# A change to a kernel

A Trainium2 kernel in Tile. Each change is traced through the code before it is run; then its result is given, and at the end why.

## The inputs

From the reference program:

~~~python
D_MODEL = 1024
BATCH = 1
SEQ = 512
DEPTH = 2
HEAD_DIM = 64
MLA_HEADS = 6
MLA_NOPE = 64
MLA_ROPE = 32
MLA_V = 64
MLA_QK = MLA_NOPE + MLA_ROPE
Q_LORA = 256
KV_LORA = 128
SWA_HEADS = 6
SWA_KV_HEADS = 2
SWA_GROUP = SWA_HEADS // SWA_KV_HEADS
WINDOW = 128
SB_HEADS = 4
BLOCK = 128
NUM_BUCKETS = 32
MAX_DISTANCE = 128
D_FF = 2816
ROPE_THETA = 10000.0
EPS = 1e-6
MLA_WIDTH = MLA_HEADS * MLA_V
SWA_WIDTH = SWA_HEADS * HEAD_DIM
SB_WIDTH = SB_HEADS * HEAD_DIM
D_MIX = MLA_WIDTH + SWA_WIDTH + SB_WIDTH
IN_SIZES = (Q_LORA, KV_LORA, MLA_ROPE,
            SWA_HEADS * HEAD_DIM, SWA_KV_HEADS * HEAD_DIM, SWA_KV_HEADS * HEAD_DIM,
            3 * SB_HEADS * HEAD_DIM)
D_IN = Q_LORA + KV_LORA + MLA_ROPE + (SWA_HEADS + 2 * SWA_KV_HEADS) * HEAD_DIM + 3 * SB_HEADS * HEAD_DIM
GRID_W = 64
CTX_LEN = 256
D_MIX_2 = D_MODEL
ATT_W = D_MIX_2 // 2
N_HEADS = ATT_W // HEAD_DIM
N_KV_HEADS = 2
GQA_GROUP = N_HEADS // N_KV_HEADS
KV_W = N_KV_HEADS * HEAD_DIM
CONV_K = 31
def setup_inputs(seed=0):
    out = dict(first_inputs(seed))
    for name, value in second_inputs(seed + 1).items():
        if name != "x":
            out[name + "_2"] = value
    return out
def setup_inputs(seed=0):
    import zlib
    import numpy as np
    out = dict(_drawn_inputs(seed))
    spreads = {}
    factors = {'q_a_norm': 5.783,
     'mla_q_norm': 6.277,
     'mla_k_norm': 6.503,
     'swa_q_norm': 5.161,
     'swa_k_norm': 5.638,
     'sinks': 8.0,
     'ctx_2': 4.221,
     'b_ada_2': 5.412,
     'norm_g_2': 8.0,
     'attn_sink_2': 8.0,
     'conv_b_2': 8.0,
     'conv_ln_g_2': 8.0,
     'conv_ln_b_2': 8.0,
     'b_four_2': 8.0,
     'final_g_2': 2.735}
    for name, (base, spread) in spreads.items():
        noise = np.random.default_rng([zlib.crc32(name.encode()), seed]).standard_normal(out[name].shape)
        drawn = base * np.exp(spread * noise) if base else spread * noise
        out[name] = __import__('jax').numpy.asarray(drawn.astype(out[name].dtype))
    for name, factor in factors.items():
        out[name] = (out[name] * factor).astype(out[name].dtype)
    return out
~~~

## The kernel

This version passes the check below. Parts that the changes do not touch are left out, as marked.

~~~python
import math
from contextlib import ExitStack
import numpy as np
import concourse.bass as bass
import concourse.tile as tile
from concourse import mybir
from concourse._compat import with_exitstack
F32 = mybir.dt.float32
F32R = mybir.dt.float32r
BF16 = mybir.dt.bfloat16
I32 = mybir.dt.int32
AF = mybir.ActivationFunctionType
ALU = mybir.AluOpType
AX = mybir.AxisListType
PSUM = bass.MemoryType.PSUM
DRAM = bass.MemoryType.DRAM
L = 2
EPS = 1e-6
NEG = -1e30
SB = 10
NF = 22
WARM = (7, 8, 8)
TAGS = 'zbzb'
EARLY = ()
MIX = 'nb sp0 nb s0 s0 s0 sp1 s1 s1 na s1 na na na na na na s2 s2 la la s2 s3 s3 w0 p0 p0 p0 w0 s3 gs t0 t0 p1 w1 p1 w0 w0 t0 p2 p1 t0 w1 w1 t1 t0 t1 p2 t1 t1 p2 t1 w1 w2 w2 t2 t2 w2 w2 gw t2 t2 t2 gl'
BIAS_POOL = (4, 5)
BGF, BGD = 5, 3
LO_POOL = (2, 5)
PACEF = (5, 1)
PACEO = (5, 3)
FILL = (1, 0, 1, 0, 1, 0)
CV = (8, 8)
CTX_ORDER = (2, 3, -1, 1, 0)
CTX_CONV = 10
CTX_AT = 0
CTX_FILL = 1
CTX_FIRST = 8
GT = "bb"
CTX_AHEAD = 2
HALVES = ((0, 11), (11, 22))
LNEXP = "natural_log_exp_and_others"
SILU = "silu_and_others"
EXP = "exp_and_others"
SET_OF = ({AF.Ln: LNEXP, AF.Exp: LNEXP, AF.Silu: SILU, AF.Sin: SILU}, {AF.Ln: LNEXP, AF.Exp: EXP, AF.Tanh: EXP})
COLS, ROWS = {}, {}
def _reg(table, spec):
    o = 0
    for name, n in spec:
        table[name] = (o, n)
        o += n
    return o
NCOL = _reg(COLS, [
    ("b_mod", L * 72), ("norm_g", L * 24), ("qa", L * 2), ("kva", L), ("mq", L), ("mk", L),
    ("sq", L), ("sk", L), ("on", L * 8), ("b_ada", L * 24), ("ng2", L * 8), ("cvb", L * 2),
    ("lng", L * 2), ("lnb", L * 2), ("bf", L * 2), ("fg", 8), ("cvw", L * 62)])
NROW = _reg(ROWS, [
    ("sinks", L * 6), ("asink", L * 8), ("rel", 32 * 6), ("gq", L * 32), ("gk", L * 32),
    ("freq", 16)])
def bucket_starts():
    n = np.arange(1, 129).astype(np.float32)
    large = 16 + (np.log(n / np.float32(16)) / np.float32(math.log(8.0)) * np.float32(16)).astype(np.int32)
    large = np.minimum(large, 31)
    full = np.where(n < 16, n.astype(np.int32), large)
    return [float(n[np.argmax(full >= b)]) for b in range(1, 32)]
@with_exitstack
def body(ctx, tc, t, dbg):
    nc = tc.nc
    pool = lambda name, **kw: ctx.enter_context(tc.tile_pool(name=name, bufs=1, **kw))
# ... lines 69 to 74 left out
    def nm(s):
        uid[0] += 1
        return f"{s}_{uid[0]}"
    def bank(tag="b"):
        return pp.tile([128, 512], F32, tag=tag, bufs=4, name=nm(tag))
    def stg(n=512, dt=F32):
        return sp.tile([128, 512], dt, tag="s", bufs=SB, name=nm("s"))[:, 0:n]
    def four(s, tag="o", dt=F32):
        return op.tile([128, 1024], dt, tag=tag, bufs=3 if tag == "o" else 2, name=nm(s))
    def slot(i, dt=F32R, n=512):
        return ap_.tile([128, 512], dt, tag=f"a{i}", name=nm(f"a{i}"))[:, 0:n]
    def hslot(w, k, dt=F32R):
        return hp.tile([128, 512], dt, tag=f"h{w}{k}", name=nm(f"h{w}{k}"))
    def tiny(n):
        return cst.tile([128, 16], F32, tag="tiny", bufs=16, name=nm("tiny"))[:, 0:n]
    cur = {"block": 0, "set": None, "load": None, "ops": []}
    def order(after, before):
        tc.add_manual_dep(after, before.name, mybir.DependencyInfo(
            mybir.DependencyClass.NoSync, mybir.DependencyReason.DATA), reason="table set")
    def act(out, in_, func, want=None, **kw):
        want = want or SET_OF[cur["block"]].get(func)
        if want is None:
            return act_eng.activation(out, in_, func, **kw)
        if cur["set"] != want:
            ld = act_eng.preload_act_table_set(want)
            ld = getattr(ld, "ins", ld)
            for o in cur["ops"]:
                order(ld, o)
            cur.update(set=want, load=ld, ops=[])
        i = act_eng.activation(out, in_, func, **kw)
        i = getattr(i, "ins", i)
        order(i, cur["load"])
        cur["ops"].append(i)
        return i
    anchor = [None]
    def mark(i):
        anchor[0] = getattr(i, "ins", i)
    def behind(i):
        if anchor[0] is not None:
            order(i if isinstance(i, mybir.Instruction) else i.ins, anchor[0])
    def copy(out, in_, scale=1.0):
        return act_eng.activation(out, in_, AF.Copy, scale=scale)
    def tt(out, a, b, o, eng=None):
        return (eng or dve).tensor_tensor(out=out, in0=a, in1=b, op=o)
    def ts(out, a, s1, o1, s2=None, o2=None, eng=None):
        kw = {} if o2 is None else {"op1": o2}
        (eng or dve).tensor_scalar(out=out, in0=a, scalar1=s1, scalar2=s2, op0=o1, **kw)
    def stt(out, a, s, b, o0, o1, **kw):
        return dve.scalar_tensor_tensor(out=out, in0=a, scalar=s, in1=b, op0=o0, op1=o1, **kw)
    def f(x):
        return x.bitcast(F32)
    def split(hi, lo, src, scale=None, eng=None):
        if scale is None:
            copy(hi, src)
            tt(lo, src, f(hi), ALU.subtract, eng)
        else:
            copy(hi, src, scale)
            stt(lo, src, scale, f(hi), ALU.mult, ALU.subtract)
    def mm3(out, w, x, start, stop, **kw):
        (wh, wl), (xh, xl) = w, x
        pe.matmul(out, wh, xh, start=start, stop=False, **kw)
        pe.matmul(out, wh, xl, start=False, stop=False, **kw)
        lastmm[0] = pe.matmul(out, wl, xh, start=False, stop=stop, **kw)
    lastmm = [None]
    def warm(n):
        if lastmm[0] is None or not n:
            return
        a = getattr(lastmm[0], "ins", lastmm[0])
        ps = bank("z")
        for _ in range(n):
            i = pe.matmul(ps, identr, swm, start=True, stop=True)
            order(getattr(i, "ins", i), a)
    def cut(pair, *idx):
        return tuple(a[idx] for a in pair)
    def wload(src, parts, after=None, eng=dve):
        raw = wp.tile([128, 2048], F32, tag="raw", bufs=2, name=nm("raw"))
        n = parts[-1][1]
        ld = sync.dma_start(raw[:, 0:n], src)
        if after is not None:
            order(getattr(ld, "ins", ld), after)
        out = []
        for c0, c1 in parts:
            hi = wp.tile([128, 1024], F32R, tag="wh", bufs=3, name=nm("wh"))
            lo = wp.tile([128, 1024], F32R, tag="wl", bufs=3, name=nm("wl"))
            copy(hi[:, 0:c1 - c0], raw[:, c0:c1])
            tt(lo[:, 0:c1 - c0], raw[:, c0:c1], f(hi[:, 0:c1 - c0]), ALU.subtract, eng)
            out.append((hi, lo))
        return out
    def wjoin(srcs, n):
        out = [(wp.tile([128, 1024], F32R, tag="wh", bufs=3, name=nm("wh")),
                wp.tile([128, 1024], F32R, tag="wl", bufs=3, name=nm("wl")))
               for _ in range(-(-n * len(srcs) // 1024))]
        for i, src in enumerate(srcs):
            raw = wp.tile([128, 2048], F32, tag="raw", bufs=2, name=nm("raw"))
            sync.dma_start(raw[:, 0:n], src)
            a = i * n
            while a < (i + 1) * n:
                b = min(a // 1024 * 1024 + 1024, (i + 1) * n)
                hi, lo = cut(out[a // 1024], slice(None), slice(a % 1024, a % 1024 + b - a))
                split(hi, lo, raw[:, a - i * n:b - i * n], eng=gp)
                a = b
        return out
    def wload_slots(src, slots, eng):
        raw = wp.tile([128, 2048], F32, tag="raw", bufs=2, name=nm("raw"))
        sync.dma_start(raw, src)
        out = []
        for i in range(4):
            a = (slot(slots[2 * i]), slot(slots[2 * i + 1]))
            split(*a, raw[:, i * 512:(i + 1) * 512], eng=eng)
            out.append(a)
        return out
    cols = cst.tile([128, NCOL], F32, name="cols")
    sync.dma_start(cols, t["cols"])
    rows = cst.tile([128, NROW], F32, name="rows")
    sync.dma_start(rows, t["rows"].broadcast_to([128, NROW]))
    def col(name, i, n=1, p=128):
        o = COLS[name][0] + i
        return cols[0:p, o:o + n]
    def row(name, i, n):
        o = ROWS[name][0] + i
        return rows[:, o:o + n]
    nsinks = L * 14
    nrows = cst.tile([128, nsinks], F32, name="nrows")
    def nrow(name, i, n):
        o = ROWS[name][0] + i
        return nrows[:, o:o + n]
    def filled(name, n, v):
        a = cst.tile([128, n], F32, name=name)
        gp.memset(a, v)
        return a
    def rounded(name, a, n):
        r = cst.tile([128, n], F32R, name=name)
        gp.tensor_copy(r, a)
        return r
# ... lines 209 to 212 left out
    ident = cst.tile([128, 128], F32, name="ident")
# ... lines 214 to 227 left out
    swm = cst.tile([128, 512], F32R, name="swm")
    bef = cst.tile([128, 128], F32R, name="bef")
# ... lines 230 to 239 left out
    X = []
    for k in range(8):
        a = xp.tile([128, 512], F32, name=f"x{k}")
# ... lines 243 to 247 left out
    def load_c(name, tag):
        a = cst.tile([128, 1024], F32, tag="cbc", name=nm("c")) if tag == "cbc" else four("c")
        sync.dma_start(a, t[name].broadcast_to([128, 1024]))
        i = act(a, a, AF.Silu)
        behind(i)
        cs[name] = a
    modtiles = {}
    def modtile(l, j):
        if (l, j) not in modtiles:
            modtiles[l, j] = cst.tile([128, 8], F32, name=f"mod{l}_{j}")
        return modtiles[l, j]
    def mod_dots(src, pairs, tag="m"):
        raw = four("mraw", tag)
        sync.dma_start(raw, src)
        for n, (vec, dst) in enumerate(pairs):
            if n + 1 < len(pairs):
                o = sp.tile([128, 1024], BF16, tag="s", bufs=SB, name=nm("scr"))
            else:
                o = raw
            behind(stt(o, raw, 1.0, vec, ALU.mult, ALU.mult, accum_out=dst))
    load_c("c", "cbc")
    MOD = {}
    def mod1_gen(l, js):
        for j in js:
            r = modtile(l, j)
            for k in range(8):
                mod_dots(t["wmod"][l * 72 + j * 8 + k], [(cs["c"], r[:, k:k + 1])])
                if k == 7:
                    b = col("b_mod", l * 72 + j * 8, 8)
                    tt(r, r, b, ALU.add)
                    if j in (1, 4, 7):
                        stt(r, r, 1.0, col("norm_g", l * 24 + (j // 3) * 8, 8), ALU.add, ALU.mult)
                    elif j in (2, 8):
                        ts(r, r, 0.5, ALU.mult)
                    MOD[l, j] = r
                yield
    def mods_first(ks):
        if (0, 0) not in MOD:
            MOD[0, 0], MOD[0, 1] = modtile(0, 0), modtile(0, 1)
        sh, A = MOD[0, 0], MOD[0, 1]
        for k in ks:
            c = slice(k, k + 1)
            for j, r in enumerate((sh, A)):
                mod_dots(t["wmod"][j * 8 + k], [(cs["c"], r[:, c])], "om"[(2 * k + j) % 5 % 2])
                tt(r[:, c], r[:, c], col("b_mod", j * 8 + k), ALU.add)
            stt(A[:, c], A[:, c], 1.0, col("norm_g", k), ALU.add, ALU.mult)
    MOD2 = {}
    def mod2_gen(l):
        load_c("c2", "Vh")
        load_c("cc", "Vl")
        for j in range(3):
            vecs = ["c2"] if (l == 1 and j == 2) else ["c2", "cc"]
            rs = {v: cst.tile([128, 8], F32, name=f"ada{l}_{j}_{v}") for v in vecs}
            for k in range(8):
                mod_dots(t["wada"][l * 24 + j * 8 + k], [(cs[v], rs[v][:, k:k + 1]) for v in vecs])
                if k == 7:
                    for v in vecs:
                        tt(rs[v], rs[v], col("b_ada", l * 24 + j * 8, 8), ALU.add)
                        if j == 1:
                            stt(rs[v], rs[v], 1.0, col("ng2", l * 8, 8), ALU.add, ALU.mult)
                        MOD2[l, j, v] = rs[v]
                yield
    background = []
    def bg(n=1):
        for _ in range(n):
            while background:
                try:
                    next(background[0])
                    break
                except StopIteration:
                    background.pop(0)
    def run(gen):
        for _ in gen:
            pass
    def rsqrt(v, n):
        g = cst.tile([128, 16], I32, tag="tiny", bufs=16, name=nm("guess"))[:, 0:n]
        ts(g, v.bitcast(I32), 1, ALU.logical_shift_right)
        ts(g, g, -1.0, ALU.mult, 1597463007.0, ALU.add)
        y, z = g.bitcast(F32), tiny(n)
        for _ in range(3):
            stt(z, y, -0.5, y, ALU.mult, ALU.mult)
            tt(z, z, v, ALU.mult)
            stt(y, z, 1.5, y, ALU.add, ALU.mult)
        return y
    def rsqrt_ln(v, n):
        y, z = tiny(n), tiny(n)
        act(y, v, AF.Ln)
        act(y, y, AF.Exp, LNEXP, scale=-0.5)
        stt(z, y, -0.5, y, ALU.mult, ALU.mult)
        tt(z, z, v, ALU.mult)
        stt(y, z, 1.5, y, ALU.add, ALU.mult)
        return y
    def rsqrt_act(src, n, over):
        y, z, v = tiny(n), tiny(n), tiny(n)
        act(y, src, AF.Ln, scale=1.0 / over, bias=epsc)
        act(y, y, AF.Exp, LNEXP, scale=-0.5)
        ts(v, src, 1.0 / over, ALU.mult, EPS, ALU.add)
        stt(z, y, -0.5, y, ALU.mult, ALU.mult)
        tt(z, z, v, ALU.mult)
        stt(y, z, 1.5, y, ALU.add, ALU.mult)
        return y
    def colsum(tiles, n, fill=0):
        ps = bank("z")
        for m, a in enumerate(tiles):
            if m == len(tiles) - 1:
                warm(fill)
            for i in range(n // 128):
                lastmm[0] = pe.matmul(ps[:, i:i + 1], a[:, i * 128:(i + 1) * 128], one, start=m + i == 0,
                                      stop=True, skip_group_check=True)
        return ps[:, 0:n // 128]
    def squares(tiles, n, eng=gp):
        acc = None
        for i, a in enumerate(tiles):
            s = stg(n)
            act_eng.activation(s, a, AF.Square)
            if acc is None:
                acc = s
            elif i < len(tiles) - 1:
                tt(acc, acc, s, ALU.add, eng)
            else:
                return [acc, s]
        return [acc]
    def spread(cols_, n):
        pb = bank("z")[:, 0:n]
        for i in range(n // 128):
            lastmm[0] = pe.matmul(pb[:, i * 128:(i + 1) * 128], cols_[:, i:i + 1].to_broadcast([128, 128]),
                                  ident, start=True, stop=True)
        return pb
    def inv_rms(sq, n, over, ln=True, fill=(0, 0, 0)):
        if ln:
            r = rsqrt_act(colsum(sq, n, fill[0]), n // 128, over)
            warm(fill[1])
            r = spread(r, n)
            warm(fill[2])
            return r
        v = tiny(n // 128)
        ts(v, colsum(sq, n), 1.0 / over, ALU.mult, EPS, ALU.add)
        return spread(rsqrt(v, n // 128), n)
    def rms_cols(sq, n=512, over=1024, fill=0):
        return rsqrt_act(colsum(sq, n, fill), n // 128, over)
    def norm_mod(xs, n, A, sh, dst, sq=None, cols_=None):
        y = spread(cols_, n) if cols_ is not None else inv_rms(sq or squares(xs, n), n, 1024, fill=WARM)
        los = []
# ... lines 391 to 401 left out
    TH = (slice(0, 256), slice(256, 512))
    class Ending:
        def __init__(self, use):
            self.use = use
            self.done = None
        def early(self):
            self.acc = squares(X[0:6], 512)
        def half(self, c):
            sq = [a[:, c] for a in self.acc]
            for k in (6, 7):
                sq.append(stg(256))
                act_eng.activation(sq[-1], X[k][:, c], AF.Square)
            r = colsum(sq, 256)
            self.done = [lastmm[0]]
            y = spread(rsqrt_act(r, 2, 1024), 256)
            self.done.append(lastmm[0])
            self.use(y, c)
        def pace(self, d, i, at):
            if self.done and i == at[d]:
                a, b = (getattr(z, "ins", z) for z in (lastmm[0], self.done[d]))
                order(a, b)
    def modulated(A, sh):
        h = []
        def use(y, c):
            if not h:
                h.extend(h_tiles())
            los = []
            for k in range(8):
                u = stg(256)
                i = stt(u, X[k][:, c], A[:, k:k + 1], y, ALU.mult, ALU.mult)
                if k > 1:
                    order(getattr(i, "ins", i), los[k - 2])
                hi, lo = cut(h[k], slice(None), c)
                act_eng.activation(hi, u, AF.Identity, bias=sh[:, k:k + 1])
                if k in LO_POOL:
                    v = stg(256)
                    act_eng.activation(v, u, AF.Identity, bias=sh[:, k:k + 1])
                    tt(lo, v, f(hi), ALU.subtract, gp)
                else:
                    i = stt(lo, u, sh[:, k:k + 1], f(hi), ALU.add, ALU.subtract)
                los.append(getattr(i, "ins", i))
            mark(los[-1])
        return Ending(use), h
    def h_tiles():
        return [(hslot("h", k), hslot("l", k)) for k in range(8)]
    def gu_load(src, eng=dve):
        return [cut(a, slice(None), slice(i * 512, i * 512 + 512))
                for a in wload(src, [(0, 1024), (1024, 2048)], eng=eng) for i in range(2)]
    def ffn(l, gu, dn, js, ji, per_f, per_d, h=None, sq=None, first=(), side=None, ending=None):
        byhalf = h is not None
        if not byhalf:
            h = h_tiles()
            norm_mod(X, 512, MOD[l, js + 1], MOD[l, js], h, sq)
        def upd(d, ps, c=slice(None)):
            i = stt(X[d][:, c], ps, MOD[l, ji][:, d:d + 1], X[d][:, c], ALU.mult, ALU.add)
            mark(i)
        for half, (f0, f1) in enumerate(HALVES):
            acts = []
            for fi in range(f0, f1):
                w = first[fi] if fi < len(first) else gu_load(t[gu][l * NF + fi], gp if fi == 0 else dve)
                tag = "z" if fi == 2 and first else "b"
                pg, pu = bank(tag), bank(tag)
                for c in TH if byhalf and fi == 0 else (slice(0, 512),):
                    for k in range(8):
                        o = (k % 2) * 256
                        hk = cut(h[k], slice(None), c)
                        mm3(pg[:, c], cut(w[k // 2], slice(None), slice(o, o + 128)), hk, k == 0, k == 7)
                        mm3(pu[:, c], cut(w[k // 2], slice(None), slice(o + 128, o + 256)), hk, k == 0, k == 7)
                s = stg()
                act(s, pg, AF.Silu)
                mark(tt(s, s, pu, ALU.mult))
                i = fi - f0
                a = (slot(2 * i), slot(2 * i + 1))
                split(*a, s)
                acts.append(a)
                bg(per_f)
            n = f1 - f0
            for d in range(6 if half and ending else 8):
                w = wload(t[dn][l * 16 + half * 8 + d], [(0, 768), (768, n * 128)])
                ps = bank("z")
                for i in range(n):
                    j, c = (0, i * 128) if i < 6 else (1, (i - 6) * 128)
                    mm3(ps, cut(w[j], slice(None), slice(c, c + 128)), acts[i], i == 0, i == n - 1)
                if half and d >= CTX_AT and side:
                    side = None if next(side) else side
                upd(d, ps)
                bg(per_d)
        if ending:
            w = wjoin([t[dn][l * 16 + 14 + d] for d in range(2)], n * 128)
            ending.early()
            for c in TH:
                for d in range(2):
                    ps = bank()[:, 0:256]
                    for i in range(n):
                        o = (d * n + i) * 128
                        mm3(ps, cut(w[o // 1024], slice(None), slice(o % 1024, o % 1024 + 128)),
                            cut(acts[i], slice(None), c), i == 0, i == n - 1)
                        ending.pace(d, i, PACEF)
                    upd(6 + d, ps, c)
                ending.half(c)
    CT = cst.tile([128, 4, 16], F32, name="CT")
    ST = cst.tile([128, 4, 16], F32, name="ST")
    bias_d = dp.tile([3, 128, 1024], F32, name="bias_d")
    def positions():
# ... lines 506 to 509 left out
        pci = cst.tile([128, 4], I32, name="pci")
        sync.dma_start(pci, t["posc"])
        pc = cst.tile([128, 4], F32, name="pc")
# ... lines 513 to 543 left out
        return n
    def bias_gen():
        n = positions()
        accs = [four("bacc") for _ in range(3)]
        dl = stg(192).rearrange("p (b h) -> p b h", h=6)
        rel = row("rel", 0, 192).rearrange("p (b h) -> p b h", h=6)
        gp.tensor_copy(dl[:, 0], rel[:, 0])
        tt(dl[:, 1:32], rel[:, 1:32], rel[:, 0:31], ALU.subtract)
        nv = n.rearrange("p (n k) -> p n k", n=4)
        yield
        for b, thr in enumerate(bucket_starts()):
            g = stg()
            gv = g.rearrange("p (n k) -> p n k", n=4)
            ts(g, n, thr, ALU.is_ge)
            for p in range(3):
                av = accs[p].rearrange("p (i n k) -> p i n k", n=4, i=2)
                for i in range(2):
                    d = dl[:, b + 1, p * 2 + i:p * 2 + i + 1]
                    d0 = dl[:, 0, p * 2 + i:p * 2 + i + 1]
                    if p * 2 + i in BIAS_POOL:
                        if b == 0:
                            act_eng.activation(av[:, i], gv, AF.Identity, scale=d, bias=d0)
                        else:
                            m = stg()
                            copy(m, g, d)
                            tt(av[:, i], av[:, i], m.rearrange("p (n k) -> p n k", n=4), ALU.add, gp)
                    elif b == 0:
                        ts(av[:, i], gv, d, ALU.mult, dl[:, 0, p * 2 + i:p * 2 + i + 1], ALU.add)
                    else:
                        stt(av[:, i], gv, d, av[:, i], ALU.mult, ALU.add)
                yield
        for p in range(3):
            sync.dma_start(bias_d[p], accs[p])
        yield
    def proj_t(src, h, n, ntiles=2, tag="b", byhalf=False):
        wd = ntiles * 128
        w = wload(src, [(0, 4 * wd), (4 * wd, 8 * wd)])
        ps = [bank(tag)[:, 0:n] for _ in range(ntiles)]
        for th in TH if byhalf else (slice(0, n),):
            for k in range(8):
                for j in range(ntiles):
                    c = (k % 4) * wd + j * 128
                    mm3(ps[j][:, th], cut(w[k // 4], slice(None), slice(c, c + 128)),
                        cut(h[k], slice(None), th), k == 0, k == 7)
        return ps
    def proj_gen(src, h, n, done):
        w = wload(src, [(0, 1024), (1024, 2048)])
        ps = [bank()[:, 0:n] for _ in range(2)]
        for k in range(8):
            for j in range(2):
                c = (k % 4) * 256 + j * 128
                mm3(ps[j], cut(w[k // 4], slice(None), slice(c, c + 128)), h[k], k == 0, k == 7)
            if k % 2 and k < 7:
                yield
        done(ps)
        yield
    def proj_n(srcs, h, width, ntt):
        ps = [bank()[:, 0:width] for _ in range(ntt)]
        per = 8 // len(srcs)
        for s, src in enumerate(srcs):
            hf = per // 2
# ... lines 605 to 612 left out
    def headsum(dst, ps, nh, hd, scale=1.0):
        s = stg(nh * hd)
        act_eng.activation(s, ps, AF.Square, scale=scale)
        dve.tensor_reduce(out=dst, in_=s.rearrange("p (h d) -> p h d", h=nh), axis=AX.X, op=ALU.add)
    def bc(a, shape):
        while len(a.shape) < len(shape):
            a = a.unsqueeze(len(a.shape))
        return a.to_broadcast(shape)
    def vtile(p):
        v = tuple(vp.tile([128, 768], F32R, tag=f"V{g}{p}", name=nm(f"V{g}{p}")) for g in "hl")
        for a in v:
            gp.memset(f(a).rearrange("p (t x) -> p t x", x=192)[:, :, 64:128], 0.0)
        return tuple(a.rearrange("p (t x) -> p t x", x=192) for a in v)
    def v_evac(v, i, src, scale=None):
        sv = src.rearrange("p (j d) -> p j d", j=2)
        hi, lo = (a[:, i].rearrange("p (j d) -> p j d", d=64)[:, 0:3:2] for a in v)
        if scale is None:
            copy(hi, sv)
            tt(lo, sv, f(hi), ALU.subtract)
        else:
            copy(hi, sv, scale)
            stt(lo, sv, scale, f(hi), ALU.mult, ALU.subtract)
    def vhalf(v, i, r):
        return cut(v, slice(None), i, slice(r * 64, r * 64 + 128))
    def scale_rows(x, c):
        ts(x, x, c, ALU.mult, 0.0, ALU.add, eng=gp)
    def strict(a, o):
        gp.affine_select(out=a[:, o:o + 128], in_=a[:, o:o + 128], pattern=[[1, 128]],
                         compare_op=ALU.is_gt, fill=0.0, base=0, channel_multiplier=-1)
    def four_r(s):
        return four(s + "h", "o", F32R), four(s + "l", "m", F32R)
# ... lines 644 to 652 left out
        def store():
            big = four_r("sb")
            c = stg(512, F32R)
            return big, (c[:, 0:256], c[:, 256:512])
        def part(st, j, n):
            o = place[j][2]
            return cut(st[1], slice(None), slice(0, n)) if o is None else cut(st[0], slice(None), slice(o, o + n))
# ... lines 660 to 759 left out
    def latent_proj(l, g, w3, cq, ckv, skv, ekv, kper, v, qk):
        (wq, oq), (wkv, okv) = (((w3[o // 1024]), o % 1024) for o in (g * 640, g * 640 + 384))
        for hf in range(2):
            qkt = wp.tile([128, 1024], F32, tag="wh" if hf == 0 else "wl", bufs=3, name=nm("qk"))
# ... lines 764 to 808 left out
    def latent_turn(l, qk, slots):
        T = []
# ... lines 811 to 821 left out
    def latent_scores(q, k):
        big = wp.tile([128, 2048], F32, tag="raw", bufs=2, name=nm("E"))
        E = []
        for n in range(4):
            N = (n + 1) * 128
# ... lines 827 to 838 left out
    def latent_probs(E):
        big = four_r("pt")
        c = stg(512, F32R)
        P = []
# ... lines 843 to 851 left out
    def latent_out(P2, v, O):
        po = bank("z")
        for i in range(2):
            for j in range(4):
                mm3(po[:, j * 128:512], vhalf(v, j, i), P2[i][j], i + j == 0, i + j == 4)
        copy(O, po)
    CG, SG = {}, {}
    def rope(x, cg, sg, nh):
        n = 2 * nh * 32
        s = stg(2 * n)
        av, bv = (s[:, i * n:(i + 1) * n].rearrange("p (t h d) -> p t h d", t=2, h=nh) for i in range(2))
        wide = lambda z, n: z.unsqueeze(2).to_broadcast([128, 2, nh, n])
        tt(av, x, wide(cg, 32), ALU.mult, gp)
        tt(bv[:, :, :, 0:16], x[:, :, :, 16:32], wide(sg[:, :, 0:16], 16), ALU.mult, gp)
        tt(bv[:, :, :, 16:32], x[:, :, :, 0:16], wide(sg[:, :, 16:32], 16), ALU.mult, gp)
        tt(x, av, bv, ALU.add, gp)
    def rope_tables(l):
        for n in "qk":
            c = cst.tile([128, 4, 32], F32, tag=f"CG{n}", name=nm("CG"))
            s = cst.tile([128, 4, 32], F32, tag=f"SG{n}", name=nm("SG"))
            g = row("g" + n, l * 32, 32)
            for h in range(2):
                gh = g[:, h * 16:(h + 1) * 16].unsqueeze(1).to_broadcast([128, 4, 16])
                tt(c[:, :, h * 16:(h + 1) * 16], CT, gh, ALU.mult, gp)
                tt(s[:, :, (1 - h) * 16:(2 - h) * 16], ST, gh, ALU.mult, gp)
            ts(s[:, :, 0:16], s[:, :, 0:16], -1.0, ALU.mult, eng=gp)
            CG[n], SG[n] = c, s
    def group_norm(O, l, base, over, mix):
        y = inv_rms(squares([o for o in O], 512), 512, over)
        for i, o in enumerate(O):
            s = stg()
            stt(s, o, col("on", l * 8 + base + i), y, ALU.mult, ALU.mult)
            mix[base + i] = ((hslot("h", base + i), hslot("l", base + i)) if base == 6 else
                             tuple(slot((16 if base == 0 else 8) + 2 * i + j) for j in range(2)))
            split(*mix[base + i], s, eng=gp if i % 2 else dve)
    def out_proj(src, l, y, n, ks, after, upd, cs=range(4), ending=None, mid=None):
        k0, k1 = min(ks), max(ks) + 1
        km = k1 if k1 - k0 <= 4 else (k0 + k1) // 2
        parts = [(0, (km - k0) * 256)] + ([((km - k0) * 256, (k1 - k0) * 256)] if km < k1 else [])
        for c in cs:
            w = wload(t[src][l * 4 + c][:, k0 * 256:k1 * 256], parts, after)
            byhalf = ending and c == 3
            if byhalf:
                if mid:
                    mid()
                ending.early()
            for th in TH if byhalf else (slice(0, n),):
                for j in range(2):
                    ps = bank()[:, 0:th.stop - th.start]
                    for i, k in enumerate(ks):
                        m, o = (0, k - k0) if k < km else (1, k - km)
                        o = o * 256 + j * 128
                        mm3(ps, cut(w[m], slice(None), slice(o, o + 128)), cut(y[k], slice(None), th),
                            i == 0, i == len(ks) - 1)
                        if byhalf:
                            ending.pace(j, i, PACEO)
                    upd(2 * c + j, ps, th)
                if byhalf:
                    ending.half(th)
    def mixer(l, h, ending):
        rope_tables(l)
        V = [vtile(p) for p in range(3)]
# ... lines 914 to 937 left out
        def sp(p):
            ps = proj_t(t["wt"][l * 3 + p], h, 512, tag=TAGS[p], byhalf=p == 0)
            a = (slot(4 * p), slot(4 * p + 1))
            split(*a, ps[0], scale=0.125)
            b = (slot(4 * p + 2), slot(4 * p + 3))
            split(*b, ps[1])
            g_["sqk", p] = a, b
            yield
        def s(p, r):
            def po():
                if r == 0:
                    g_["spo", p] = bank("z")
                return g_["spo", p]
            yield from stick(r, *g_["sqk", p], V[p], po)
            if r == 1:
                O[6 + p] = stg()
                copy(O[6 + p], po())
            yield
        def na():
            ps = proj_n([t["wna"][l * 2 + i] for i in range(2)], h, 416, 4)
            kper = cst.tile([128, 4, 32], F32, tag="kper", name=nm("kper"))
            g_["kper"] = kper
            g_["kpe2"] = kpe2 = cst.tile([128, 4], F32, tag="kpe2", name=nm("kpe2"))
# ... lines 961 to 993 left out
        def la():
# ... lines 995 to 1006 left out
            g_["va"] = va = cst.tile([128, 4], F32, tag="va", name=nm("va"))
# ... lines 1008 to 1010 left out
            g_["skv"] = skv = cst.tile([128, 4], F32, tag="skv", name=nm("skv"))
# ... lines 1012 to 1014 left out
        def lp(g):
            if g == 0:
                ek = cst.tile([128, 16], F32, tag="ekv", name=nm("ekv"))
# ... lines 1018 to 1031 left out
        def w(p):
            S = []
            yield from window(l, p, g_["qs"][p], g_["ks"], S)
            def out():
                O[3 + p] = hslot("l", 3 + p, F32)
                return O[3 + p]
            yield from window_out(p, S, V[2], out)
        def t_(g):
            T = g_["T", g]
# ... lines 1041 to 1051 left out
        def norm(base, n, over):
            group_norm(O[base:base + n], l, base, over, mix)
            yield
        def upd(d, ps, c):
            stt(X[d][:, c], ps, MOD[l, 5][:, d:d + 1], X[d][:, c], ALU.mult, ALU.add)
        def x():
            for c in range(4):
                out_proj("wout", l, mix, 512, EARLY, None, upd, (c,))
                yield
        live = {}
        make = {"nb": nb, "na": na, "la": la, "x": x}
        make.update({f"sp{p}": (lambda p=p: sp(p)) for p in range(2)})
        make.update({f"s{i}": (lambda i=i: s(i // 2, i % 2)) for i in range(4)})
        make.update({f"p{g}": (lambda g=g: lp(g)) for g in range(3)})
        make.update({f"w{g}": (lambda g=g: w(g)) for g in range(3)})
        make.update({f"t{g}": (lambda g=g: t_(g)) for g in range(3)})
        make.update({"gs": lambda: norm(6, 2, 256), "gw": lambda: norm(3, 3, 384), "gl": lambda: norm(0, 3, 384)})
        for name in MIX.split():
            if name not in live:
                live[name] = make[name]()
            next(live[name])
        for name, gen in live.items():
            assert next(gen, None) is None, name
        out_proj("wout", l, mix, 512, [k for k in (6, 7, 4, 5, 3, 0, 1, 2) if k not in EARLY], g_["last"], upd,
                 ending=ending)
    def halves(slots, k, dt=F32R):
        key = (slots[k // 2], dt)
        if k % 2 == 0:
            hv[key] = slot(slots[k // 2], dt)
        return hv[key][:, (k % 2) * 256:(k % 2) * 256 + 256]
    hv = {}
    pre = []
    def silu2(out, ps):
        act(out, ps, AF.Tanh, scale=0.5)
        stt(out, out, 1.0, ps, ALU.add, ALU.mult)
    def glu(pa, pb, u, n):
        v = u[:, 15:15 + n]
        act(v, pb, AF.Tanh, scale=0.5)
        stt(v, v, 1.0, pa, ALU.add, ALU.mult)
        gp.memset(u[:, 0:15], 0.0)
        gp.memset(u[:, 15 + n:30 + n], 0.0)
    def conv_gen(l, us, accs, n):
        cw = cst.tile([128, 62], F32, tag="cw", name=nm("cw"))
        ts(cw, col("cvw", l * 62, 62), 0.5, ALU.mult)
        yield
        for k in range(31):
            for j in range(2):
                x, w, a = us[j][:, k:k + n], cw[:, j * 31 + k:j * 31 + k + 1], accs[j]
                if k == 0:
                    ts(a, x, w, ALU.mult, col("cvb", l * 2 + j), ALU.add)
                else:
                    stt(a, x, w, a, ALU.mult, ALU.add)
            yield
    def conv_norm(accs, n):
        m = tiny(n // 128)
        ts(m, colsum(accs, n), 1.0 / 256, ALU.mult)
        ps = spread(m, n)
        for j in range(2):
            tt(accs[j], accs[j], ps, ALU.subtract)
        y = inv_rms(squares(accs, n), n, 256, False)
        for j in range(2):
            tt(accs[j], accs[j], y, ALU.mult)
    def conv_out(l, accs, gates, n, ys):
        for j in range(2):
            th = stg(n)
            ts(accs[j], accs[j], col("lng", l * 2 + j), ALU.mult, col("lnb", l * 2 + j), ALU.add)
            act(th, accs[j], AF.Tanh, scale=0.5)
            tt(gates[j], gates[j], accs[j], ALU.mult, gp)
            stt(accs[j], th, 1.0, gates[j], ALU.add, ALU.mult)
            split(*ys[j], accs[j], scale=0.25)
# ... lines 1122 to 1183 left out
    def attn_ctx(l, q, kc, vc, gates, ys, more):
        E = {}
        def scores(u):
            p, i = divmod(u, 2)
            rr = slice(i * 64, i * 64 + 64)
            ps = bank("z")
            for n in range(2):
                mm3(ps[:, n * 256:n * 256 + 256], cut(q[p], rr, slice(n * 128, n * 128 + 128)),
                    cut(kc, rr, slice(None)), n == 0, True, skip_group_check=n == 1)
            E[u] = e = stg()
            soft(l, i, p, [(ps[:, n * 256:n * 256 + 256], e[:, n * 256:n * 256 + 256]) for n in range(2)])
# ... lines 1195 to 1220 left out
    def attn_x(l, q, k, v, kc, vc, gates, ys, place, more):
        E = {}
        step = [0]
        def scores(u, ns):
# ... lines 1225 to 1228 left out
            for n in ns:
                lo, hi = max(n - 1, 0), min(n + 1, 3)
                N = (hi - lo + 1) * 128
# ... lines 1232 to 1238 left out
                if cb is None:
                    mm3(b[:, 256:512], qn, cut(kc, rr, slice(None)), False, True, skip_group_check=True)
                    N = 512
# ... lines 1242 to 1270 left out
        def after():
            more(step[0])
            step[0] += 1
# ... lines 1274 to 1293 left out
    def ctx_norm(l, src, tiles):
        C = []
        for i in range(2):
            a = four("ctx")
            sync.dma_start(a, src[i])
            C.extend(a[:, k * 256:(k + 1) * 256] for k in range(4))
        hc = [tuple(hslot(*z)[:, 0:512] for z in (tiles[i], tiles[4 + i])) for i in range(4)]
        hc = [cut(hc[k // 2], slice(None), slice(k % 2 * 256, k % 2 * 256 + 256)) for k in range(8)]
        norm_mod(C, 256, MOD2[l, 1, "cc"], MOD2[l, 0, "cc"], hc)
        return hc
# ... lines 1304 to 1319 left out
    def ctx_gen(l, kvs):
        hc = ctx_norm(l, t["ctx"], [("h", k) for k in range(8)])
        yield
        kt = tuple(vp.tile([128, 768], F32R, tag=f"V{g}2", name=nm("kc")) for g in "hl")
# ... lines 1324 to 1355 left out
        def gate(c, ps):
            for j in range(2):
                a = halves((8, 9, 10, 11), 2 * c + j, F32)
                silu2(a, ps[j])
                gates[2 * c + j] = a
        def four_in(ps):
            for j in range(2):
                fu.append((halves((12,), j), halves((13,), j)))
                split(*fu[-1], ps[j])
        def rest():
            for c in CTX_ORDER:
                done = four_in if c < 0 else lambda ps: gate(c, ps)
                yield from proj_gen(t["wt2"][l * 7 + (2 if c < 0 else 3 + c)], hc, 256, done)
            pre.append(x_norm(0, pre.pop()))
            yield
# ... lines 1371 to 1373 left out
        def more():
            for _ in range(CTX_FILL):
                next(fill, None)
            for _ in range(2):
                next(conv, None)
        ys = [(halves((18, 19, 20, 21), k), halves((0, 1, 2, 3), k)) for k in range(8)]
        after = attn_ctx(l, q, kc, vc, gates, ys[0:4], more)
# ... lines 1381 to 1392 left out
        def upd(d, ps, c):
            c = stg(256)
            sl = (d // 4, slice(None), slice(d % 4 * 256, d % 4 * 256 + 256))
            sync.dma_start(c, t["ctx"][sl])
            stt(c, ps, MOD2[l, 2, "cc"][:, d:d + 1], c, ALU.mult, ALU.add)
            sync.dma_start(ctx_d[sl], c)
        out_proj("wout2", l, ys, 256, (0, 1, 2, 3, 6, 7, 4, 5), after, upd)
        yield
    ctx_d = dp.tile([2, 128, 1024], F32, name="ctx_d")
    def x_norm(l, cols_=None):
        h = h_tiles()
        norm_mod(X, 512, MOD2[l, 1, "c2"], MOD2[l, 0, "c2"], h, cols_=cols_)
        return h
    def layer2(l, rot, kc, vc, side, late, h, ending, mid=None):
        v = vtile(0)
        byhalf = len(h) > 0
# ... lines 1409 to 1433 left out
        def gate(c, ps):
            for j in range(2):
                a = slot(2 * c + j, F32)
                silu2(a, ps[j])
                gates[2 * c + j] = a
# ... lines 1439 to 1453 left out
        def four_in(ps):
            for j in range(2):
                fu.append((slot(18 + 2 * j), slot(19 + 2 * j)))
                split(*fu[-1], ps[j])
        ys = [None] * 8
        def rest():
            for c in (0, 1, None):
                if c == 1:
                    run(conv)
                    conv_norm(accs, 512)
                done = four_in if c is None else lambda ps: gate(c, ps)
                yield from proj_gen(t["wt2"][l * 7 + (2 if c is None else 3 + c)], h, 512, done)
                if c is None:
                    ys[4:6] = [(slot(j), hslot("l", 6 + j)) for j in range(2)]
                    conv_out(l, accs, gates[0:2], 512, ys[4:6])
            ys[6:8] = [(slot(2 + j), slot(18 + j)) for j in range(2)]
            yield from fourier_gen(l, fu, 512, gates[2:4], ys[6:8], "dft512",
                                   lambda i: (hslot("h", i % 4), hslot("l", i % 4)))
        fill = rest()
        def more(i):
            for _ in range(FILL[i % 6]):
                next(fill, None)
            next(conv, None)
        after = attn_x(l, q, k, v, kc, vc, gates, ys,
                       lambda p: (slot(4 + p), slot(8 + 2 * p)), more)
        run(fill)
        def upd(d, ps, c):
            stt(X[d][:, c], ps, MOD2[l, 2, "c2"][:, d:d + 1], X[d][:, c], ALU.mult, ALU.add)
        late()
        out_proj("wout2", l, ys, 512, (4, 5, 6, 7, 0, 1, 2, 3), after, upd, ending=ending, mid=mid)
    def rotate(src, tab, nh):
        a, b = stg(nh * 64), stg(nh * 64)
        dve.tensor_tensor(out=a.rearrange("p (h d) -> p h d", h=nh), in0=src.rearrange("p (h d) -> p h d", h=nh),
                          in1=tab[:, 0:64].unsqueeze(1).to_broadcast([128, nh, 64]), op=ALU.mult)
        v5 = lambda z, w: z.rearrange("p (h a w d) -> p h a w d", a=2, w=2, d=16)[:, :, :, w]
        sn = tab[:, 64:128].rearrange("p (a w d) -> p a w d", a=2, w=2)
        for w in range(2):
            dve.tensor_tensor(out=v5(b, w), in0=v5(src, 1 - w),
                              in1=sn[:, :, w].unsqueeze(1).to_broadcast([128, nh, 2, 16]), op=ALU.mult)
        tt(a, a, b, ALU.add, gp)
        return a
    kvs = []
    side = ctx_gen(0, kvs)
    sq0 = squares(X, 512, dve)
    mods_first((0, 1))
    w0 = [gu_load(t["gu1"][0], gp)]
    mods_first((2, 3))
    for i in (1, 2):
        w0.append(wload_slots(t["gu1"][i], list(range(22 - 8 * i, 30 - 8 * i)), gp))
        mods_first((2 * i + 2, 2 * i + 3))
    h = None
    for l in range(L):
        if l == 0:
            background.extend([mod1_gen(0, (2, 3, 4)), bias_gen(), mod1_gen(0, (5, 6, 7))])
        else:
            background.append(mod2_gen(0))
        ending, hn = modulated(modtile(l, 4), modtile(l, 3))
        if l == 0:
            ffn(l, "gu1", "dn1", 0, 2, BGF, BGD, sq=sq0, first=w0, ending=ending)
        else:
            ffn(l, "gu1", "dn1", 0, 2, 2, 3, h, ending=ending)
        bg(1000)
        h = hn
        ending, hn = modulated(modtile(l, 7), modtile(l, 6))
        mixer(l, h, ending)
        h = hn
        background.extend([mod1_gen(0, (8,)), mod1_gen(1, range(9))] if l == 0 else [mod2_gen(1)])
        ending, hn = modulated(modtile(1, 1), modtile(1, 0)) if l == 0 else (None, None)
        ffn(l, "gu2", "dn2", 6, 8, 3, 2, h, side=side if l else None, ending=ending)
        h = hn
        bg(1000)
    rot = cst.tile([128, 1024], F32, tag="cbc", name="rot")
    sync.dma_start(rot[:, 0:512], t["rot"])
    rot = rot[:, 0:512].rearrange("p (t x) -> p t x", t=4)
    cur["block"] = 1
    while len(kvs) < 4:
        next(side)
    next(side)
    kt, vt, kv, _ = kvs
    got = {}
    def late():
        got["hc"] = ctx_norm(1, ctx_d, [("h", 4), ("h", 5), ("h", 6), ("h", 7), ("l", 4), ("l", 5), ("h", 2), ("l", 2)])
    def mid():
        got["kv"] = ctx_kv(1, got["hc"], kt, vt)
    ending, hn = modulated(MOD2[1, 1, "c2"], MOD2[1, 0, "c2"])
    layer2(0, rot, *kv, side, late, (), ending, mid)
    osrc = t["out"].rearrange("(k p) t -> k p t", p=128)
    def finish(y, c):
        for k in range(8):
            stt(X[k][:, c], X[k][:, c], col("fg", k), y, ALU.mult, ALU.mult)
            sync.dma_start(osrc[k][:, c], X[k][:, c])
    layer2(1, rot, *got["kv"], iter(()), lambda: None, hn, Ending(finish))
def _chunks(w, cols, per):
    K = w.shape[0] // 128
    out = []
    for c in range(0, len(cols), per):
        a = np.stack([w[:, cols[c + j]].reshape(K, 128, -1) for j in range(per)], axis=2)
        out.append(a.transpose(1, 0, 2, 3).reshape(128, -1))
    return np.stack(out)
def layout(inp):
# ... lines 1554 to 1561 left out
    a["wada"] = g["w_ada_2"].transpose(0, 2, 1).reshape(L * 24, 128, 1024)
    for n, s in (("gu1", "w_ffn1_gu"), ("gu2", "w_ffn2_gu")):
        a[n] = g[s].reshape(L, 8, 128, 2, NF, 128).transpose(0, 4, 2, 1, 3, 5).reshape(L * NF, 128, 2048)
    for n, s in (("dn1", "w_ffn1_down"), ("dn2", "w_ffn2_down")):
        a[n] = g[s].reshape(L, 2, 11, 128, 8, 128).transpose(0, 1, 4, 3, 2, 5).reshape(L * 16, 128, 1408)
    w = g["w_in"]
    T = lambda o: slice(o, o + 128)
# ... lines 1569 to 1571 left out
    a["wckv"] = np.concatenate([_chunks(w[l], [T(256)], 1) for l in range(L)])
    hd = lambda o, hs: np.concatenate([np.arange(o + 64 * h, o + 64 * h + 64) for h in hs])
    nb = np.concatenate([np.arange(800, 928), np.arange(sb + 512, sb + 768), np.arange(928, 1056)])
    na = np.concatenate([np.arange(384, 416), hd(416, (0, 3, 1, 4, 2, 5))])
    for n, ix in (("wnb", nb), ("wna", na)):
        a[n] = w[:, :, ix].reshape(L, 2, 4, 128, len(ix)).transpose(0, 1, 3, 2, 4).reshape(L * 2, 128, -1)
    uq = g["w_uq"].reshape(L, 2, 128, 3, 192)
    ukv = g["w_ukv"].reshape(L, 128, 6, 2, 64)
# ... lines 1580 to 1587 left out
    D = [T(128 * d) for d in range(8)]
# ... lines 1589 to 1634 left out
_DBG = None
def kernel(**inputs):
    import concourse.bacc as bacc
    from concourse.bass_utils import run_bass_kernel_spmd
    nc = bacc.Bacc("TRN2", target_bir_lowering=False, num_devices=1)
    arrays = layout(inputs)
    t = {n: nc.dram_tensor(n, a.shape, mybir.dt.from_np(a.dtype), kind="ExternalInput").ap()
         for n, a in arrays.items()}
    t["out"] = nc.dram_tensor("out", (1024, 512), F32, kind="ExternalOutput").ap()
    with tile.TileContext(nc, schedule_with_timeline_sim=True) as tc:
        body(tc, t, _DBG and (lambda name, ap: _DBG(nc, name, ap)))
    r = run_bass_kernel_spmd(nc, [arrays], core_ids=[0])
    return np.ascontiguousarray(r.results[0]["out"].T)[None]
~~~

## The check

Each version is built for the chip and then run in the instruction-level simulator with its race detector on. The run must end, and the outputs must be finite and agree with the reference within bounds. A version can fail by a data race, a semaphore race, a deadlock, NaN or inf, wrong values, a read of memory that it has not written, or a refusal by the build. The simulator fills memory that was never written with NaN and refuses most reads of bytes that still belong to an earlier tile. Tile gives a tile its slot at its first write; tiles of one tag take their slots in the order in which the code first writes them, while other ready work may be reordered; a deadlock over slots is found when the kernel is built. The race detector takes semaphore waits and drains, with what follows from them, as order. Queue order serves between TensorE's matmuls and transposes, except in the row-tile case below; on another engine it does not order a compute instruction's write after an earlier compute instruction's read, whatever the distance. It also counts as data races, when nothing orders them, two engines on one PSUM bank and 32-partition quadrant, reads included; two matmuls from different row tiles of one tiling mode into one bank and quadrant; and two Pool instructions in which different Q7 cores both read or both write the same 16 partitions, the cores being counted from each operand's start partition. A wait on an engine's compute instruction covers its earlier compute instructions. Most reads of SBUF or PSUM bytes last written under another tensor's name are refused, padding included.

## Change 1, to the kernel above

~~~diff
--- before.py
+++ after.py
@@ -24,7 +24,9 @@
 EARLY = ()
 MIX = 'nb sp0 nb s0 s0 s0 sp1 s1 s1 na s1 na na na na na na s2 s2 la la s2 s3 s3 w0 p0 p0 p0 w0 s3 gs t0 t0 p1 w1 p1 w0 w0 t0 p2 p1 t0 w1 w1 t1 t0 t1 p2 t1 t1 p2 t1 w1 w2 w2 t2 t2 w2 w2 gw t2 t2 t2 gl'
 BIAS_POOL = (4, 5)
-BGF, BGD = 5, 3
+DOT, BUCKET = 1.3, 3.3
+SPARE_F, SPARE_D = 5.0, 3.8
+MIX_DOTS = 2
 LO_POOL = (2, 5)
 PACEF = (5, 1)
 PACEO = (5, 3)
@@ -108,7 +110,7 @@
         return i
     anchor = [None]
     def mark(i):
-        anchor[0] = getattr(i, "ins", i)
+        anchor[0] = i if isinstance(i, mybir.Instruction) else i.ins
     def behind(i):
         if anchor[0] is not None:
             order(i if isinstance(i, mybir.Instruction) else i.ins, anchor[0])
@@ -280,7 +282,7 @@
                     elif j in (2, 8):
                         ts(r, r, 0.5, ALU.mult)
                     MOD[l, j] = r
-                yield
+                yield DOT
     def mods_first(ks):
         if (0, 0) not in MOD:
             MOD[0, 0], MOD[0, 1] = modtile(0, 0), modtile(0, 1)
@@ -308,14 +310,24 @@
                         MOD2[l, j, v] = rs[v]
                 yield
     background = []
+    def bg_step():
+        while background:
+            try:
+                return next(background[0]) or 0.0
+            except StopIteration:
+                background.pop(0)
+        return None
     def bg(n=1):
         for _ in range(n):
-            while background:
-                try:
-                    next(background[0])
-                    break
-                except StopIteration:
-                    background.pop(0)
+            bg_step()
+    owed = [0.0]
+    def bg_for(spare):
+        owed[0] += spare
+        while owed[0] > 0:
+            c = bg_step()
+            if c is None:
+                return
+            owed[0] -= c
     def run(gen):
         for _ in gen:
             pass
@@ -474,7 +486,8 @@
                 a = (slot(2 * i), slot(2 * i + 1))
                 split(*a, s)
                 acts.append(a)
-                bg(per_f)
+                if fi >= len(first):
+                    per_f()
             n = f1 - f0
             for d in range(6 if half and ending else 8):
                 w = wload(t[dn][l * 16 + half * 8 + d], [(0, 768), (768, n * 128)])
@@ -485,8 +498,10 @@
                 if half and d >= CTX_AT and side:
                     side = None if next(side) else side
                 upd(d, ps)
-                bg(per_d)
+                per_d()
         if ending:
+            if first:
+                bg(1000)
             w = wjoin([t[dn][l * 16 + 14 + d] for d in range(2)], n * 128)
             ending.early()
             for c in TH:
@@ -550,7 +565,7 @@
         gp.tensor_copy(dl[:, 0], rel[:, 0])
         tt(dl[:, 1:32], rel[:, 1:32], rel[:, 0:31], ALU.subtract)
         nv = n.rearrange("p (n k) -> p n k", n=4)
-        yield
+        yield 2 * BUCKET
         for b, thr in enumerate(bucket_starts()):
             g = stg()
             gv = g.rearrange("p (n k) -> p n k", n=4)
@@ -571,7 +586,7 @@
                         ts(av[:, i], gv, d, ALU.mult, dl[:, 0, p * 2 + i:p * 2 + i + 1], ALU.add)
                     else:
                         stt(av[:, i], gv, d, av[:, i], ALU.mult, ALU.add)
-                yield
+                yield BUCKET
         for p in range(3):
             sync.dma_start(bias_d[p], accs[p])
         yield
@@ -1070,6 +1085,7 @@
             if name not in live:
                 live[name] = make[name]()
             next(live[name])
+            bg(MIX_DOTS)
         for name, gen in live.items():
             assert next(gen, None) is None, name
         out_proj("wout", l, mix, 512, [k for k in (6, 7, 4, 5, 3, 0, 1, 2) if k not in EARLY], g_["last"], upd,
@@ -1504,22 +1520,25 @@
     h = None
     for l in range(L):
         if l == 0:
-            background.extend([mod1_gen(0, (2, 3, 4)), bias_gen(), mod1_gen(0, (5, 6, 7))])
+            background.extend([mod1_gen(0, (2,)), bias_gen(), mod1_gen(0, (3, 4))])
         else:
             background.append(mod2_gen(0))
         ending, hn = modulated(modtile(l, 4), modtile(l, 3))
         if l == 0:
-            ffn(l, "gu1", "dn1", 0, 2, BGF, BGD, sq=sq0, first=w0, ending=ending)
+            ffn(l, "gu1", "dn1", 0, 2, lambda: bg_for(SPARE_F), lambda: bg_for(SPARE_D), sq=sq0, first=w0,
+                ending=ending)
         else:
-            ffn(l, "gu1", "dn1", 0, 2, 2, 3, h, ending=ending)
+            ffn(l, "gu1", "dn1", 0, 2, lambda: bg(2), lambda: bg(3), h, ending=ending)
         bg(1000)
+        if l == 0:
+            background.append(mod1_gen(0, (5, 6, 7)))
         h = hn
         ending, hn = modulated(modtile(l, 7), modtile(l, 6))
         mixer(l, h, ending)
         h = hn
         background.extend([mod1_gen(0, (8,)), mod1_gen(1, range(9))] if l == 0 else [mod2_gen(1)])
         ending, hn = modulated(modtile(1, 1), modtile(1, 0)) if l == 0 else (None, None)
-        ffn(l, "gu2", "dn2", 6, 8, 3, 2, h, side=side if l else None, ending=ending)
+        ffn(l, "gu2", "dn2", 6, 8, lambda: bg(3), lambda: bg(2), h, side=side if l else None, ending=ending)
         h = hn
         bg(1000)
     rot = cst.tile([128, 1024], F32, tag="cbc", name="rot")
~~~

### Trace

1. The diff by hunk.
   - Constants: BGF and BGD go; DOT, BUCKET, SPARE_F, SPARE_D and MIX_DOTS come.
   - `mark`: an `isinstance` test replaces `getattr`.
   - `mod1_gen` yields 1.3.
   - `bg_step`, `bg_for` and `owed` are new; `bg` calls `bg_step`.
   - `ffn`: per_f and per_d become callables, per_f is skipped while fi < len(first), and `bg(1000)` comes before `wjoin` if `first`.
   - `bias_gen` yields 6.6, then 3.3 for each bucket.
   - `mixer`: `bg(2)` after each MIX token. It touches op tag "m", modtiles (0,5..7) and `cs["c"]`.
   - Main loop: the queue becomes (2), bias, (3,4); (5,6,7) is queued before the mixer; lambdas replace the counts.

2. Constants. The printed uses of BGF and BGD were in the first `ffn` call, now replaced by lambdas. All five new names are module globals defined before `body` runs. No printed line reads a removed name.

3. `mark`. In the printed lines its arguments are `tt(...)` in `ffn`, the `stt` result in `upd`, and `los[-1]` in `modulated`. The first two are engine results, which the file elsewhere unwraps with `.ins`. `los[-1]` was already unwrapped by `los.append(getattr(i, "ins", i))`, so `isinstance` holds and it is kept whole. Can the anchor be something without a name? This matters now, because mixer dots call `behind` with the anchor left by `modulated.use`. k=7 is not in LO_POOL, so los[7] is the DVE `stt`; the new form keeps the instruction and `order` reads `.name` from it.

4. `bg_step` and `bg_for`. Can the loop spin for ever or stop early? `next(...) or 0.0` turns a bare yield into 0.0. The bare yield is the last one of `bias_gen`, so the next trip meets StopIteration and pops it. None is returned only once the list is empty, and `bg_for` then returns. An exhausted generator is popped and the next one is started in the same call, as the old `bg` did.

5. Is MOD[0,2] set before `upd` looks it up? In half 0, fi=0,1,2 call nothing (len(w0)=3); fi=3..10 call `bg_for(5.0)`.
   - fi=3: owed 5.0, four dots cost 5.2, leaving -0.2.
   - fi=4: owed 4.8, four dots, leaving -0.4.
   The eighth dot has k==7, adds b_mod, scales by 0.5 (j=2) and sets MOD[0,2] before its yield. The first `upd` of half 0 comes after fi=10. The key exists and the write precedes the read in trace order.

6. `bias_gen` starts at fi=5 with owed 4.6: the old generator pops, `positions` and the setup run, and owed becomes -2.0. Total spare is 8·5 + 8·3.8 = 70.4 in half 0 and 11·5 + 6·3.8 = 77.8 in half 1, together 148.2. Costs are 10.4 + 6.6 + 31·3.3 + 16·1.3 = 140.1. Even if this sum fell short, the new `bg(1000)` would drain what is left, far fewer than 1000 steps. The part of `positions` left out is not judged; its place inside the Silu phase of ffn1 is as before.

7. Are modtile(0,3) and modtile(0,4) written before `ending.half` reads them? They now come last in the queue. `if first: bg(1000)` stands before `wjoin`, `ending.early()` and both `ending.half(c)`. w0 is a non-empty list, so it runs. j=4 gets its norm_g `stt` at k==7, inside the drain. All eight columns of both tiles are therefore traced ahead of `use`, and Tile makes the RAW edges. `bias_d`, CT and ST are also finished before the mixer.

8. Tag "o" (3 slots) is wholly taken by the three bias accumulators. Does anything else in ffn1 need "o" meanwhile? `mod_dots` in `mod1_gen` uses "m"; the `mods_first` tiles in "o" were written before and end at their dots. The (3,4) dots follow bias in the queue and take "m". The accumulators' last readers are the three stores, with nothing of tag "o" queued between. The bias `stg` tiles (dl, g, m) in "s" belong to the same kind of interleaving as before, merely more or fewer per call; dl ends with bias, ahead of `ending.early()`.

9. Mixer dots. MIX has more than 60 tokens, each followed by `bg(2)`. The queue holds 24 dots: tokens 1-4 finish j=5, tokens 5-8 j=6, tokens 9-12 j=7. The 13th token pops the generator and later calls return at once. `upd` reads MOD[0,5] in `out_proj`, after the whole MIX loop. `modulated(modtile(0,7), modtile(0,6))` only takes the tiles beforehand; its reads come in `ending.half` inside that `out_proj`. The final norm_g `stt` for j=7 happened at token 12, so no stale half-made value is read.

10. Tag "m" in the mixer: 2 slots, shared with the low halves of `four_r` (stick stores, latent probs; their bodies are partly left out). Can a `mraw` between two such tiles close a cycle? Take A and B both live, then mraw, then C in code order. mraw waits for A or B to be released. Neither's last reader reads mraw, and the release of at least one of them cannot need C, since C already had to wait for one of those two slots in the two-slot program. After its DMA, mraw needs only `cs["c"]`, the modtile and the anchor, all older. Its one DVE `stt` writes back onto raw and releases it; C follows. The transient delays but adds no back edge, whatever the left-out bodies hold.

11. Does the new NoSync edge hide a real dependency or point forward? The anchor during the mixer is los[7] of the ffn1 ending. It reads modtile(0,3) and u, and writes an "hl" tile; the dots write modtile(0,5..7) columns and raw. No byte is shared, and the anchor is older than every dot. `cs["c"]` sits in cst tag "cbc"; the next tile of that tag is `rot`, after both layers, so its bytes stay under their own name.

12. Operands in the moved dots: the `stt` has raw and vec both fp32 SBUF from partition 0, with a [128,1] accum_out. The start quadrants agree, so the hang rule on two differing SBUF inputs in the Trainium skill's VectorE page does not arise. No PSUM bank is touched, no Pool instruction is added, and no ACT function is added that would change a table set in the mixer.

13. Other calls. In l=1 ffn1, `first` is (), so fi >= 0 calls `bg(2)` on every trip and the inner drain is skipped; modtile(1,3) and (1,4) were built during l=0 ffn2. That ffn2 gives 11·3+8·2+11·3+6·2 = 94 steps for 80 dots, with MOD[0,8] after the third per_f, so modtile(1,0) and (1,1) precede its ending. In the l=1 mixer the background was emptied by `bg(1000)`, and `bg(2)` does nothing.

14. Weighing. No lookup is early, no tile is read before its columns are written, and storage does not grow. The riskiest new access is the mixer's mraw in the two "m" slots; it is closed by its single reader. The next riskiest is modtile(0,3)/(0,4), closed by the `bg(1000)` before `wjoin`. A pass is expected, with small doubt left over the partly unprinted mixer bodies.

Verdict before the run: it passes the check (chance of passing: 90 in 100).

### Result

The version passed the check. It also gave the right result on a Trainium2 chip.

## Why change 1 passed

A near version read memory that it had not written, or went out of bounds:

~~~text
RuntimeError: Attempt to read data for sbuf tensor mod0_4_301 (id: 86) accessed memory that's uninitialized
~~~

From that version to this one:

~~~diff
--- before.py
+++ after.py
@@ -26,5 +26,5 @@
 BIAS_POOL = (4, 5)
 DOT, BUCKET = 1.3, 3.3
-SPARE_F, SPARE_D = 4.8, 3.6
+SPARE_F, SPARE_D = 5.0, 3.8
 MIX_DOTS = 2
 LO_POOL = (2, 5)
@@ -501,4 +501,6 @@
                 per_d()
         if ending:
+            if first:
+                bg(1000)
             w = wjoin([t[dn][l * 16 + 14 + d] for d in range(2)], n * 128)
             ending.early()
~~~

The riskiest place was `modtile(0, 4)`, read at the end of the first `ffn` by `u = X*A*y` in `use`. Its dots now stand last in the queue, behind `bias_gen`. The `yield BUCKET` sits inside `for p in range(3)`, so buckets cost 31·3·3.3 = 306.9. With 10.4, 6.6 and 20.8 the queue costs 344.7, while the paced calls spend about 148.2 (8·5.0 + 8·3.8 + 11·5.0 + 6·3.8). That is 40 bucket steps; 53 more, the bare yield and 16 dots remain, 70 steps.

`if first: bg(1000)`, before `wjoin` and `ending.half(c)`, issues them all, so both modtiles are written before their first read.

The near version lacked that drain and had 4.8 and 3.6: 141.6 of spare, 38 bucket steps. The dots of (0,3) and (0,4) were issued only by the outer `bg(1000)`, after the reads. Its message, uninitialized `mod0_4_301`, names the tile that `use` reads first. The larger constants alone could not have cured it.

The rule is from the code and message: Tile takes its dependencies from the order in which the code issues instructions, so a later write cannot feed an earlier read. The old kernel queued `(2, 3, 4)` first, 24 steps, and its 152 paced steps covered the whole 143.

The trace in hindsight. Step 7 decided it: the `bg(1000)` stands ahead of both halves. Step 1's "3.3 for each bucket" is false: each bucket yields three times, 9.9. Step 6's "31·3.3" is false for the same reason: the term is 93·3.3 = 306.9, and "Costs are 140.1" should be 344.7, so pacing falls far short and the drain is essential, not a spare. Step 6's fallback sentence, "would drain what is left", holds: 70 steps. Step 10 argued about slot order through left-out bodies of the mixer, and step 6 left `positions` unjudged; the pass, on the chip too, settles those doubts for this build. Recounts of steps 5, 9 (64 tokens) and 13 (94 steps for 80 dots) hold.

To carry over. When background generators are repaced or requeued, count yields by their indentation inside nested loops, and find the line that forces the last producer to be issued before its first consumer is issued.
